# A change to a kernel

A Trainium2 kernel in raw Bass. Each change is traced through the code before it is run; then its result is given, and at the end why.

## The inputs

From the reference program:

~~~python
D_MODEL = 1024
BATCH = 1
SEQ = 256
DEPTH = 1
GRID_W = 64
CTX_LEN = 256
DA_HEADS = 4
DA_HEAD_DIM = 64
DA_V_DIM = 2 * DA_HEAD_DIM
DA_WIDTH = DA_HEADS * DA_V_DIM
HG_HEADS = 4
HG_HEAD_DIM = 128
HG_WIDTH = HG_HEADS * HG_HEAD_DIM
MIX_WIDTH = DA_WIDTH + HG_WIDTH
IN_WIDTH = 3 * DA_WIDTH + 5 * HG_WIDTH
SPLITS = (DA_WIDTH, 2 * DA_WIDTH, 3 * DA_WIDTH, 3 * DA_WIDTH + HG_WIDTH,
          3 * DA_WIDTH + 2 * HG_WIDTH, 3 * DA_WIDTH + 3 * HG_WIDTH, 3 * DA_WIDTH + 4 * HG_WIDTH)
CTX_KV_END = 3 * DA_WIDTH + 3 * HG_WIDTH
CTX_SPLITS = (DA_WIDTH, 2 * DA_WIDTH, 2 * DA_WIDTH + HG_WIDTH, 2 * DA_WIDTH + 2 * HG_WIDTH)
CHUNK = 64
Q_BLOCK = 128
N_EXPERTS = 16
CAPACITY_FACTOR = 2
EXPERT_FF = 1024
ROPE_THETA = 10000.0
NORM_EPS = 1e-6
DEPTH_2 = 2
N_MIXERS = 2
MLA_HEADS = 8
QK_NOPE = 128
QK_ROPE = 64
V_DIM = 128
Q_LORA = 256
KV_LORA = 128
MLA_WIDTH = MLA_HEADS * V_DIM
MLA_IN_WIDTH = Q_LORA + KV_LORA + QK_ROPE + MLA_WIDTH
ROPE_AXIS_DIM = QK_ROPE // 2
def setup_inputs(seed=0):
    out = dict(first_inputs(seed))
    for name, value in second_inputs(seed + 1).items():
        if name != "x":
            out[name + "_2"] = value
    return out
def setup_inputs(seed=0):
    import zlib
    import numpy as np
    out = dict(_drawn_inputs(seed))
    spreads = {}
    factors = {'norm_post_ffn': 3.835,
     'da_lambda_k2': 3.493,
     'ctx_2': 5.718,
     'norm_g_2': 8.0,
     'b_ada_2': 4.955,
     'mla_g_qa_2': 8.0,
     'mla_w_qup_2': 2.975,
     'mla_g_kva_2': 8.0,
     'final_g_2': 2.882}
    for name, (base, spread) in spreads.items():
        noise = np.random.default_rng([zlib.crc32(name.encode()), seed]).standard_normal(out[name].shape)
        drawn = base * np.exp(spread * noise) if base else spread * noise
        out[name] = jnp.asarray(drawn.astype(out[name].dtype))
    for name, factor in factors.items():
        out[name] = (out[name] * factor).astype(out[name].dtype)
    return out
~~~

## The kernel

This version passes the check below. Parts that the changes do not touch are left out, as marked.

~~~python
from contextlib import ExitStack
import numpy as np
import concourse.bass as bass
from concourse import mybir
ALU = mybir.AluOpType
ACT = mybir.ActivationFunctionType
F32 = mybir.dt.float32
U8 = mybir.dt.uint8
AX = mybir.AxisListType.X
P = 128
D = 1024
J = D // P
T = 256
TB = T // P
TN = 512
HEADS = 4
DH = 64
E = 16
CAP = 2 * T // E
# ... lines 20 to 23 left out
NOPE, ROPE, QL, KVL = 128, 64, 256, 128
SLOTS = 6
LATE_SLOTS = 5
EARLY_SLOTS = 4
SLOT = J * TN
# ... lines 29 to 70 left out
    out.append(np.eye(P, dtype=bool))
# ... lines 72 to 75 left out
ROWS = {}
# ... lines 77 to 85 left out
GATE_MODS = [4, 5, 10, 11, 16, 17, 22, 23]
class Steps:
    def __init__(self, eng, own, reached):
        self.eng, self.own, self.reached, self.last = eng, own, reached, None
    def did(self, ins, sem=None):
        s = sem or self.own
        self.reached[s.name] = self.reached.get(s.name, 0) + 1
        ins.then_inc(s, 1)
        self.last = (s, self.reached[s.name])
    def settle(self):
        self.eng.wait_ge(*self.last)
def block_program(nc, a, out):
    ctx = ExitStack()
    with ctx:
        sems = {}
        def sem(name):
            if name not in sems:
                sems[name] = ctx.enter_context(nc.semaphore(name))
            return sems[name]
        def sb(name, n, parts=P, dt=F32):
            return ctx.enter_context(nc.sbuf_tensor(name, [parts, n], dt))
# ... lines 107 to 119 left out
        kT = sb("kT", HEADS * 2 * T)
        vda = sb("vda", 2 * TB * TN)
        gates = sb("gates", 2 * 1024 + 2 * 1040)
        qh = sb("qh", HEADS * T)
        ilat = sb("ilat", TB * TN)
# ... lines 125 to 135 left out
        ident = C("ident")
        bank = [ctx.enter_context(nc.psum_tensor(f"bank{b}", [P, TN], F32)) for b in range(8)]
# ... lines 138 to 141 left out
        turns, used = {}, [0] * 8
        def claim(name, b):
            turns[name] = (b, used[b])
            used[b] += 1
        def pe_take(pe, name):
            b, n = turns[name]
            if n:
                pe.wait_ge(freed[b], n)
            return bank[b]
        def wait_filled(eng, name):
            b, n = turns[name]
            eng.wait_ge(filled[b], n + 1)
            return bank[b]
        def wait_copied(eng, name):
            b, n = turns[name]
            eng.wait_ge(freed[b], n + 1)
        def fills(ins, name):
            ins.then_inc(filled[turns[name][0]], 1)
        def frees(steps, ins, name):
            b, n = turns[name]
            ins.then_inc(freed[b], 1)
            steps.last = (freed[b], n + 1)
        def wtile(w, n0, n=TN):
            return w[:, n0:n0 + n].rearrange("(j p) n -> p j n", p=P)
        w_in = a["w_in"][0]
        stream = []
        def tile(name, src):
            stream.append((name, src))
        def mod_tile(i):
            l, o = divmod((i - 12) * TN, 3 * D)
            tile(("ada", i), wtile(a["w_ada"][0], i * TN) if i < 12 else wtile(a["w_ada_2"][l], o))
        for i in FIRST_MODS:
            mod_tile(i)
        order = iter(COLUMN_MODS)
        for t in (3, None, 4, None, 6, None, 5, None, None, 1, None, None, 0, None, None, None, None, 2, None, 7):
            if t is None:
# ... lines 178 to 186 stand in the diff
        slot_of, turn_of = {}, {}
        slot_uses = [0] * SLOTS
        late = [(("min", 0), wtile(a["mla_w_in_2"][0], 0, 448)),
                (("qup",), a["mla_w_qup_2"][0].rearrange("(j p) n -> p j n", p=P)),
                (("kvup",), a["mla_w_kvup_2"][0].rearrange("(j p) n -> p j n", p=P)),
                (("min", 1), wtile(a["mla_w_in_2"][0], 448)),
                (("min", 2), wtile(a["mla_w_in_2"][0], 960)),
                (("mout", 0), wtile(a["mla_w_out_2"][0], 0)),
                (("mout", 1), wtile(a["mla_w_out_2"][0], TN)),
                (("fin", 0), wtile(a["fno_w_in_2"][0], 0)),
                (("fin", 1), wtile(a["fno_w_in_2"][0], TN)),
                (("fin", 2), wtile(a["fno_w_in_2"][0], 2 * TN)),
                (("fin", 3), wtile(a["fno_w_in_2"][0], 3 * TN)),
                (("fout", 0), wtile(a["fno_w_out_2"][0], 0)),
                (("fout", 1), wtile(a["fno_w_out_2"][0], TN))]
        mod_seq = FIRST_MODS + COLUMN_MODS + GATE_MODS
        mod_turn = {i: k for k, i in enumerate(mod_seq)}
# ... lines 204 to 206 left out
        for i, (name, _) in enumerate(stream):
            place(name, i % EARLY_SLOTS)
        expert_turn0 = list(slot_uses)
        for s in range(SLOTS):
            slot_uses[s] += E
        for i, (name, _) in enumerate(late):
            place(name, i % LATE_SLOTS)
        def last_reader(name):
            kind = name[0]
# ... lines 216 to 227 left out
        def wait_tile(pe, name, j=J, n=TN):
            s = slot_of[name]
            pe.wait_ge(landed[s], 16 * (turn_of[name] + 1))
            return slot_view(s, j, n)
        rows, bias_rows = gates[0:N_ROWS, P:2 * P], gates[0:N_BIAS, 0:P]
        scr = ring[:, EARLY_SLOTS * SLOT:SLOTS * SLOT]
# ... lines 234 to 252 left out
        colof = lambda n: cols[:, ROWS[n][0]:ROWS[n][0] + ROWS[n][1]]
        act_cols = [act32[:, l * 256:(l + 1) * 256].rearrange("p (j m) -> p j m", j=J) for l in range(2)]
        ssq = small[:, 0:8]
        rr = small[:, 8:16]
# ... lines 257 to 262 left out
        cf = small[:, 64:80]
# ... lines 264 to 269 left out
        mc = modc[:, :].rearrange("p (s k j) -> p s k j", k=2, j=J)
        MIX, MIXC, FFN, MLA, MLAC, FNO = range(6)
# ... lines 272 to 348 left out
            lb_turn[0] += 1
        claim_mod(12)
        for b in range(TB):
            pclaim(("g", b))
# ... lines 353 to 358 stand in the diff
                for i in range(2):
                    claim(("s", b, h, i), nq % 4)
                    nq += 1
        nt = 0
        for b in range(TB):
            for h in range(HEADS):
                if h == 0:
                    claim(("o", b), 6 + b)
# ... lines 367 to 380 stand in the diff
        for n in range(2):
            for b in range(TB):
                claim(("y", b, n), 2 * b + n)
        for b in range(TB):
# ... lines 385 to 392 left out
        for e in range(0, E, 2):
            claim(("ST", e), (e // 2) % 4)
        exp_base = list(used)
        for b in range(4):
            used[b] += E
# ... lines 398 to 457 left out
        aTb = [gates[:, 2048 + i * 512:2560 + i * 512] for i in range(2)]
        oda = gates[:, 3072:4096].rearrange("p (b n) -> p b n", b=TB)
        mix = tmpb[:, :].rearrange("p (b d) -> p b d", b=TB)
        mixT = kT[:, :].rearrange("p (j t) -> p j t", j=J)
# ... lines 462 to 468 stand in the diff
        xn = tmpb[:, :].rearrange("p (b d) -> p b d", b=TB)
        h2T = kT[:, :].rearrange("p (j t) -> p j t", j=J)
        router = qh[:, 0:J * E].rearrange("p (j e) -> p j e", j=J)
        logit = smat[:, 0:TB * E].rearrange("p (b e) -> p b e", b=TB)
        aff = smat[:, 64:64 + TB * E].rearrange("p (b e) -> p b e", b=TB)
        pos = smat[:, 128:128 + TB * E].rearrange("p (b e) -> p b e", b=TB)
        affT, work = smat[0:E, 160:416], smat[0:E, 416:672]
# ... lines 476 to 482 stand in the diff
        xin_cur = ilat[:, 0:256].rearrange("p (j c) -> p j c", j=J)
        hmT = ilat[:, 256:512].rearrange("p (j n) -> p j n", j=4)
        s_cur = ilat[:, 512:768]
        hidden_rows = state[:, 512:1024]
# ... lines 487 to 493 left out
        u2T = kT[:, :].rearrange("p (j t) -> p j t", j=J)
# ... lines 495 to 498 left out
        ckv_ctx, kp_ctx = ckv_all[:, T:2 * T], kp_all[:, T:2 * T]
# ... lines 500 to 503 left out
        qrz = vda[:, :].rearrange("p (h t) -> p h t", h=MH)
        gT = tmpb[:, :].rearrange("p (h t) -> p h t", h=MH)
        oT = kT[:, :].rearrange("p (h t) -> p h t", h=MH)
        p2 = [smat[:, i * 512:(i + 1) * 512] for i in range(2)]
        pTs = [x[:, :].rearrange("p (k t) -> p k t", k=4) for x in (ilat, qh)]
        z3 = ctxb[:, :].rearrange("p (b d) -> p b d", b=TB)
        faT = [vda[:, i * 512:(i + 1) * 512] for i in range(4)]
# ... lines 511 to 513 left out
        def modr_of(i):
            if mod_turn[i] % 2:
                return modr1[:, :]
            return gates[:, 3072:3584] if i in GATE_MODS else vda[:, 3 * TN:4 * TN]
# ... lines 518 to 524 left out
        def _(sp):
            sp.dma_start(rows, a["rows"]).then_inc(sem("rows_in"), 16)
            sp.dma_start(bias_rows, a["bias_rows"]).then_inc(sem("rows_in"), 16)
            for i, (name, src) in enumerate(stream):
                if i >= EARLY_SLOTS:
                    wait_filled(sp, last_reader(stream[i - EARLY_SLOTS][0]))
                s = slot_of[name]
                sp.dma_start(slot_view(s, src.shape[1], src.shape[2]), src).then_inc(landed[s], 16)
# ... lines 533 to 538 stand in the diff
                sp.dma_start(slot_view(s, J, TN), expert_src(w, 0, n)).then_inc(landed[s], 16)
            with sp.Fori(1, E) as e:
                for s, (w, n) in enumerate(expert_tiles):
                    b = expert_bank[s]
                    sp.wait_ge(filled[b], e + exp_base[b])
                    sp.dma_start(slot_view(s, J, TN), expert_src(w, e, n)).then_inc(landed[s], 16)
            for i, (name, src) in enumerate(late):
                s = slot_of[name]
                if i < LATE_SLOTS:
                    sp.wait_ge(filled[expert_bank[s]], E + exp_base[expert_bank[s]])
                else:
                    wait_filled(sp, last_reader(late[i - LATE_SLOTS][0]))
                sp.dma_start(slot_view(s, src.shape[1], src.shape[2]), src).then_inc(landed[s], 16)
            for b in range(TB):
                sp.wait_ge(sem("result"), b + 1)
                sp.dma_start(out[0].rearrange("(b p) d -> p b d", p=P)[:, b, :], xr3[:, b, :])\
                  .then_inc(sem("stored"), 16)
            sp.wait_ge(sem("stored"), 16 * TB)
        @block.gpsimd
        def _(pool):
# ... lines 559 to 565 left out
            for i, n in enumerate(("da_lambda_q1", "da_lambda_k1", "da_lambda_q2", "da_lambda_k2")):
# ... lines 567 to 570 left out
            pool.dma_start(scr[:, 5120:5120 + N_MASK], a["mask"]).then_inc(sem("mask_in"), 16)
# ... lines 572 to 574 left out
            pool.dma_start(c2, a["ctx_2"][0].rearrange("(b p) d -> p b d", p=P)).then_inc(sem("ctx2_in"), 16)
# ... lines 576 to 584 left out
            wait_copied(pool, ("ST", E - 2))
            with pool.Fori(0, E) as e:
                pool.wait_ge(filled[0], e + exp_base[0])
                pool.tensor_copy(xin_cur, xin_all[:, :, bass.ds(e * CAP, CAP)]).then_inc(sem("tokens"), 1)
# ... lines 589 to 595 left out
        def _(pe):
# ... lines 597 to 600 left out
            def turn_chunks(name, src, g):
                o = pe_take(pe, name)
                for jj in range(4):
                    j = 4 * g + jj
                    ins = pe.transpose(o[:, jj * P:(jj + 1) * P], src[:, j * P:(j + 1) * P], ident)
                fills(ins, name)
# ... lines 607 to 656 left out
            def tokens_out(name, w, x, b, n=TN, n0=0):
                o = pe_take(pe, name)
                fills(sum_of(o[:, 0:n], [(x[:, j, b * P:(b + 1) * P], w[:, j, n0:n0 + n]) for j in range(J)]), name)
# ... lines 660 to 749 left out
            for b in range(TB):
                o = pe_take(pe, ("oh", b))
                for h in range(HEADS):
# ... lines 753 to 756 left out
                    ins = sum_of(o[:, hs], [
                        (smat[:, c:c + P], ilat[:, b * TN + h * P:b * TN + (h + 1) * P]),
                        (XFB[:, (1 - b) * TN + h * P:(1 - b) * TN + (h + 1) * P],
                         ilat[:, (1 - b) * TN + h * P:(1 - b) * TN + (h + 1) * P]),
                        (QF_[:, c:c + P], sf),
                        (QB_[:, c:c + P], sbk)])
                fills(ins, ("oh", b))
            mod_step(12)
            w = wait_tile(pe, ("in", 7))
            for b in range(TB):
                tokens_out(("g", b), w, hT3, b)
            for s, (x, last) in enumerate(((q3, ("q",)), (k3, ("k",)))):
                for n in range(2):
# ... lines 770 to 774 left out
                    o = pe_take(pe, ("rot", s, n))
# ... lines 776 to 778 left out
                    fills(ins, ("rot", s, n))
            pe.wait_ge(sem("roped"), 1)
            def da_scores(b, h):
                for i in range(2):
# ... lines 783 to 788 stand in the diff
            da_scores(*da[0])
            for n, (b, h) in enumerate(da):
                if n + 1 < len(da):
                    da_scores(*da[n + 1])
                mod_product(GATE_MODS[n])
                pe.wait_ge(sem("a_ready"), n + 1)
                o = pe_take(pe, ("aT", b, h))
                for k in range(4):
                    ins = pe.transpose(o[:, k * P:(k + 1) * P], pbuf[2 * (n % 2)][:, k * P:(k + 1) * P], ident)
                fills(ins, ("aT", b, h))
                wait_copied(pe, ("aT", b, h))
                o = pe_take(pe, ("o", b)) if h == 0 else bank[turns[("o", b)][0]]
                ins = sum_of(o[:, h * P:(h + 1) * P],
                             [(aTb[n % 2][:, k * P:(k + 1) * P], v3[:, k, h * P:(h + 1) * P]) for k in range(4)])
# ... lines 803 to 825 stand in the diff
                    turn_chunks(("mixT", b, g), mix[:, b, :], g)
            for b in range(TB):
                for g in range(2):
                    wait_copied(pe, ("mixT", b, g))
            for n in range(2):
                w = wait_tile(pe, ("out", n))
                for b in range(TB):
                    tokens_out(("y", b, n), w, mixT, b)
            for b in range(TB):
                pe.wait_ge(sem("x1_normed"), b + 1)
                for g in range(2):
                    turn_chunks(("x1T", b, g), xn[:, b, :], g)
            pe.wait_ge(sem("h2_ready"), 1)
            pe.wait_ge(sem("router_in"), 16)
            for b in range(TB):
                o = pe_take(pe, ("logit", b))
                fills(sum_of(o[:, 0:E], [(h2T[:, j, b * P:(b + 1) * P], router[:, j, :]) for j in range(J)]),
                      ("logit", b))
            pe.wait_ge(sem("aff_ready"), 1)
            o = pe_take(pe, ("affT",))
            for b in range(TB):
                ins = pe.transpose(o[0:E, b * P:(b + 1) * P], aff[:, b, :], ident)
            fills(ins, ("affT",))
            pe.wait_ge(sem("rank_ready"), 1)
            o = pe_take(pe, ("posT",))
            for b in range(TB):
                ins = pe.transpose(o[:, b * E:(b + 1) * E], work[:, b * P:(b + 1) * P], ident[0:E, 0:E])
            fills(ins, ("posT",))
            pe.wait_ge(sem("onehot_ready"), 1)
            for j in range(J):
# ... lines 856 to 869 stand in the diff
                pe_take(pe, ("f", k // 2, k % 2))
                ins = pe.matmul(bank[4 + k][:, :], zeros[:, 0:P], zeros[:, P:P + TN], start=True, stop=False)
            ins.then_inc(sem("scattered"), 1)
            def expert(e, last):
# ... lines 874 to 878 left out
                for j in range(J):
                    for t in range(4):
                        ins = pe.matmul(bank[0][32 * t:32 * t + 32, :], xin_cur[:, j, :], w[t][:, j, :],
# ... lines 882 to 885 left out
                for k in range(4):
                    ins = pe.transpose(bank[1][:, k * P:(k + 1) * P], hidden_rows[:, k * P:(k + 1) * P], ident)
                ins.then_inc(filled[1], 1)
                pe.wait_ge(freed[1], e + (exp_base[1] + 1))
                for n in range(2):
                    pe.wait_ge(landed[4 + n], (e + (expert_turn0[4 + n] + 1)) * 16)
                    pe.wait_ge(freed[2 + n], e + exp_base[2 + n])
                    for c in range(2):
                        for q in range(4):
                            k = 2 * q + c
                            ins = pe.matmul(bank[2 + n][32 * q:32 * q + 32, :],
# ... lines 897 to 933 left out
            wq = wait_tile(pe, ("qup",), 2, MH * (NOPE + ROPE))
            wkv = wait_tile(pe, ("kvup",), 1, MH * (NOPE + KVL))
# ... lines 936 to 1043 left out
        def _(act):
            st = Steps(act, sem("act_step"), reached)
            def root_inverse(c0, n, width, signal, pairs=False):
                st.settle()
                if pairs:
                    for i in range(n):
                        st.did(act.activation(ssq[:, c0 + i:c0 + i + 1], ssq[:, c0 + 2 * i:c0 + 2 * i + 1],
                                              ACT.Identity, bias=ssq[:, c0 + 2 * i + 1:c0 + 2 * i + 2]))
                        st.settle()
                st.did(act.activation(lnb[:, c0:c0 + n], ssq[:, c0:c0 + n], ACT.Ln, bias=epsc, scale=1.0 / width))
                st.settle()
                st.did(act.activation(rr[:, c0:c0 + n], lnb[:, c0:c0 + n], ACT.Exp, scale=-0.5), sem(signal))
            def square(src, c, n=None):
                n = n or src.shape[1]
                st.did(act.activation(junk[:, 0:n], src, ACT.Square, accum_out=ssq[:, c:c + 1]))
                st.settle()
            act.wait_ge(sem("eps_set"), 1)
            wait_copied(act, "rows")
            st.did(act.activation(ecol[:, 0:32], cols[:, 0:32], ACT.Exp, scale=-1.0), sem("exp_c"))
# ... lines 1063 to 1073 left out
            def take_mod(i):
                k = mod_turn[i]
                if k >= 2:
                    p = mod_seq[k - 2]
                    wait_filled(act, ("gt" if p in GATE_MODS else "modT", p))
# ... lines 1079 to 1085 left out
            for j in range(J):
                ins = act.activation(hT3[:, j, T:2 * T], hT3[:, j, T:2 * T], ACT.Identity,
                                     bias=mc[:, MIXC, 0, j:j + 1], scale=mc[:, MIXC, 1, j:j + 1])
                st.did(ins, sem("hTc_ready")) if j == J - 1 else st.did(ins)
            act.wait_ge(sem("lb_shift"), 1)
            st.did(act.activation(lbt[:, 0:16], lbt[:, 0:16], ACT.Exp), sem("lb_exp"))
            act.wait_ge(sem("lbrow_shift"), 1)
            for l in range(2):
                st.did(act.activation(lbrow[l][:, :], lbrow[l][:, :], ACT.Exp), sem("lbrow_exp"))
            act.wait_ge(sem("lam_dot"), 1)
            st.did(act.activation(cf[:, 0:2], cf[:, 0:2], ACT.Exp), sem("lam_exp"))
            for d in range(2):
# ... lines 1098 to 1107 left out
                st.did(act.activation(ebuf[d], kg[d], ACT.Ln), sem("lf_ready"))
                act.wait_ge(sem("fc_ready"), d + 1)
                st.did(act.activation(lfc[d], kc[d], ACT.Ln), sem("lfc_ready"))
# ... lines 1111 to 1126 left out
            def decays(lo, hi):
                for k in range(lo, hi):
                    act.wait_ge(sem("distance"), k + 1)
                    st.did(act.activation(ebuf[k % 2], ebuf[k % 2], ACT.Exp), sem("decay"))
# ... lines 1131 to 1160 left out
            st.did(act.activation(KFB[:, 0:TN], KFB[:, 0:TN], ACT.Exp))
            st.did(act.activation(QB_, QB_, ACT.Exp), sem("end_decay"))
            take_mod(COLUMN_MODS[10])
            for b in range(2 * TB):
                o = wait_filled(act, ("v", b))
                frees(st, act.activation(v3[:, b, :], o[:, :], ACT.Copy), ("v", b))
                if b == 1:
                    take_mod(COLUMN_MODS[11])
            for d in range(2):
                o = wait_filled(act, ("cross", d))
                frees(st, act.activation(XFB[:, d * TN:(d + 1) * TN], o[:, :], ACT.Copy), ("cross", d))
            for b in range(TB):
                o = wait_filled(act, ("oh", b))
                for h in range(HEADS):
                    square(o[:, h * P:(h + 1) * P], 4 * b + h)
            root_inverse(0, 8, P, "rstd_oh")
            st.settle()
            for b in range(TB):
                o = wait_filled(act, ("g", b))
                st.did(act.activation(gb[:, b * TN:(b + 1) * TN], o[:, :], ACT.Exp, scale=-1.0), sem("gb_exp"))
            da = [(b, h) for b in range(TB) for h in range(HEADS)]
            def da_exp(n):
                b, h = da[n]
                if n >= 2:
                    wait_filled(act, ("aT",) + da[n - 2])
                for i in range(2):
                    act.wait_ge(sem("da_max"), 2 * n + i + 1)
                    o = bank[turns[("s", b, h, i)][0]]
# ... lines 1189 to 1225 stand in the diff
                    frees(st, act.activation(mixT[:, 4 * g:4 * g + 4, b * P:(b + 1) * P],
                                             o[:, :].rearrange("p (j t) -> p j t", j=4), ACT.Copy), ("mixT", b, g))
            def branch_norm(tag, signal, before):
                if before is not None:
                    act.wait_ge(*before)
                for b in range(TB):
                    for n in range(2):
                        o = wait_filled(act, (tag, b, n))
                        square(o[:, :], 2 * b + n)
                st.settle()
                for b in range(TB):
                    st.did(act.activation(ssum[:, b:b + 1], ssq[:, 2 * b:2 * b + 1], ACT.Identity,
                                          bias=ssq[:, 2 * b + 1:2 * b + 2]))
                st.settle()
                st.did(act.activation(lnb[:, 0:2], ssum[:, 0:2], ACT.Ln, bias=epsc, scale=1.0 / D))
                st.settle()
                st.did(act.activation(rr[:, 0:2], lnb[:, 0:2], ACT.Exp, scale=-0.5), sem(signal))
                st.settle()
            def residual_norm(k):
                for b in range(TB):
                    act.wait_ge(sem("x_updated"), TB * k + b + 1)
                    square(xr3[:, b, :], 4 + b)
                    root_inverse(4 + b, 1, D, "rstd_x")
# ... lines 1249 to 1258 left out
            for b in range(TB):
                act.wait_ge(sem("logit_max"), b + 1)
                frees(st, act.activation(aff[:, b, :], bank[turns[("logit", b)][0]][:, 0:E], ACT.Exp,
                                         bias=mx[:, b:b + 1], accum_out=rs[:, b:b + 1]), ("logit", b))
            for j in range(1, J, 2):
                o = wait_filled(act, ("xin", j))
                frees(st, act.activation(xin_all[:, j, :], o[:, :], ACT.Identity, bias=mc[:, FFN, 0, j:j + 1],
                                         scale=mc[:, FFN, 1, j:j + 1]), ("xin", j))
# ... lines 1267 to 1269 left out
            with act.Fori(0, E) as e:
                act.wait_ge(filled[0], e + (exp_base[0] + 1))
                act.activation(eg, bank[0][0:64, :], ACT.Exp, scale=-1.0).then_inc(sem("gate_exp"), 1)
# ... lines 1273 to 1276 left out
                act.activation(yb[0], bank[2][:, :], ACT.Copy).then_inc(freed[2], 1)
# ... lines 1278 to 1301 left out
            for m in range(MH // 2):
                o = wait_filled(act, ("g2", m))
                st.did(act.activation(tmpb[:, m * TN:(m + 1) * TN], o[:, :], ACT.Exp, scale=-1.0), sem("g2_exp"))
            ml = [(h, b) for h in range(MH) for b in range(TB)]
            def mla_exp(n):
# ... lines 1307 to 1309 left out
                frees(st, act.activation(p2[n % 2], bank[turns[("s2",) + ml[n]][0]][:, :], ACT.Exp,
                                         bias=mx[:, n % 2:n % 2 + 1], scale=(NOPE + ROPE) ** -0.5,
# ... lines 1312 to 1324 left out
            for m in range(MH // 2):
                o = wait_filled(act, ("fg", m))
                st.did(act.activation(gates[:, m * TN:(m + 1) * TN], o[:, :], ACT.Exp, scale=-1.0), sem("fg_exp"))
# ... lines 1328 to 1332 left out
        def _(dve):
            st = Steps(dve, sem("dve_step"), reached)
            def step(ins, signal=None):
                st.did(ins, sem(signal) if signal else None)
# ... lines 1337 to 1564 left out
                step(dve.tensor_tensor(mix[:, b, TN:2 * TN], mix[:, b, TN:2 * TN], g_, ALU.mult), "oh_normed")
# ... lines 1566 to 1595 left out
            def gate_rows(n):
                i, half = n // 2, n % 2
                o = wait_filled(dve, ("gt", GATE_MODS[n]))
                cs = slice(half * TN, (half + 1) * TN)
                frees(st, dve.tensor_tensor(G[i][:, cs], o[:, :], G[i][:, cs], ALU.add), ("gt", GATE_MODS[n]))
# ... lines 1601 to 1606 stand in the diff
                if n:
# ... lines 1608 to 1613 stand in the diff
                step(dve.reciprocal(cf[:, c:c + 2], rs[:, c:c + 2]))
                st.settle()
                step(dve.tensor_tensor(cf[:, 4 + c:5 + c], cf[:, c + 1:c + 2], lamc, ALU.mult))
                st.settle()
                step(dve.tensor_scalar(pbuf[c + 1], pbuf[c + 1], cf[:, 4 + c:5 + c], None, ALU.mult))
                st.settle()
                step(dve.scalar_tensor_tensor(pbuf[c], pbuf[c], cf[:, c:c + 1], pbuf[c + 1], ALU.mult, ALU.add),
                     "a_ready")
                if h == HEADS - 1:
                    dve.wait_ge(sem("rstd_o"), b + 1)
                    o = bank[turns[("o", b)][0]]
                    for i in range(HEADS):
                        ins = dve.scalar_tensor_tensor(mix[:, b, i * P:(i + 1) * P], o[:, i * P:(i + 1) * P],
                                                       rr[:, 4 * b + i:4 * b + i + 1], subln[:, :], ALU.mult, ALU.mult)
                        frees(st, ins, ("o", b)) if i == HEADS - 1 else step(ins)
                    st.settle()
                    step(dve.memset(cf[:, 8:9], 0.0), "mix_ready")
            gate_rows(len(da) - 1)
            def affine(x, s, signal, n=T):
# ... lines 1633 to 1657 stand in the diff
                    dve.wait_ge(sem("rstd_y"), norm)
                for b in range(TB):
                    for n in range(2):
                        o = wait_filled(dve, (tag, b, n))
                        cs = slice(n * TN, (n + 1) * TN)
                        if norm:
                            ins = dve.scalar_tensor_tensor(xn[:, b, cs], o[:, :], rr[:, b:b + 1], G[i][:, cs],
# ... lines 1665 to 1670 left out
            def normalise(k, signal):
                for b in range(TB):
                    dve.wait_ge(sem("rstd_x"), TB * k + b + 1)
                    step(dve.tensor_scalar(xn[:, b, :], xr3[:, b, :], rr[:, 4 + b:5 + b], None, ALU.mult), signal)
            def turned_in(tag, x, s, signal):
# ... lines 1676 to 1678 left out
                affine(x, s, signal)
# ... lines 1680 to 1682 left out
            for b in range(TB):
                o = wait_filled(dve, ("logit", b))
                step(dve.tensor_reduce(mx[:, 4 + b:5 + b], o[:, 0:E], AX, ALU.max))
# ... lines 1686 to 1689 left out
            step(dve.reciprocal(cf[:, 0:2], rs[:, 0:2]))
            st.settle()
            for b in range(TB):
                step(dve.tensor_scalar(aff[:, b, :], aff[:, b, :], cf[:, b:b + 1], None, ALU.mult),
                     "aff_ready" if b else None)
            o = wait_filled(dve, ("affT",))
            frees(st, dve.tensor_copy(affT, o[0:E, 0:T]), ("affT",))
            st.settle()
            for r in range(CAP // 8):
                src = affT if r == 0 else work
                step(dve.max(top8, src))
                st.settle()
                step(dve.match_replace(work, top8, src, -1.0))
# ... lines 1703 to 1709 left out
            frees(st, dve.tensor_copy(smat[:, 128:128 + TB * E], o[:, 0:TB * E]), ("posT",))
            st.settle()
            rank = C("rank").rearrange("p (a c) -> p a c", a=1).broadcast_to([P, E, CAP])
            wide = lambda x: x.rearrange("p (e c) -> p e c", c=1).broadcast_to([P, E, CAP])
            for b in range(TB):
# ... lines 1715 to 1723 stand in the diff
                                            mc[:, FFN, 0, j:j + 1], ALU.mult, ALU.add), ("xin", j))
            hidden = sem("hidden_step")
            with dve.Fori(0, E) as e:
                dve.wait_ge(sem("gate_exp"), e + 1)
# ... lines 1728 to 1731 left out
                dve.tensor_tensor(eg, eg, bank[0][0:64, :], ALU.mult).then_inc(hidden, 1)
                dve.wait_ge(hidden, e * 3 + 3)
                dve.tensor_tensor(hm, eg, bank[0][64:P, :], ALU.mult).then_inc(freed[0], 1)
                dve.wait_ge(filled[3], e + (exp_base[3] + 1))
                dve.tensor_copy(yb[1], bank[3][:, :]).then_inc(freed[3], 1)
# ... lines 1737 to 1740 left out
            for b in range(TB):
                o = bank[turns[("pa", b)][0]]
                step(dve.tensor_scalar(cqn[:, b, :], o[:, 0:QL], rr[:, b:b + 1], None, ALU.mult))
                step(dve.tensor_scalar(kvl[:, b, :], o[:, QL:QL + KVL], rr[:, 2 + b:3 + b], None, ALU.mult))
                frees(st, dve.tensor_copy(kpl[:, b, :].rearrange("p (a n) -> p a n", a=2),
                                          o[:, QL + KVL:448].rearrange("p (a n) -> p a n", a=1)
                                          .broadcast_to([P, 2, ROPE])), ("pa", b))
            st.settle()
            step(dve.memset(cf[:, 8:9], 0.0), "lat_normed")
# ... lines 1750 to 1754 left out
            step(dve.tensor_scalar(ckv_all[:, 0:T], o[:, 0:T], colof("g_kva"), None, ALU.mult))
# ... lines 1756 to 1857 left out
~~~

## The check

Each version is built for the chip and then run in the instruction-level simulator with its race detector on. The run must end, and the outputs must be finite and agree with the reference within bounds. A version can fail by a data race, a semaphore race, a deadlock, NaN or inf, wrong values, a read of memory that it has not written, or a refusal by the build. The simulator fills memory that was never written with NaN and refuses most reads of bytes that still belong to an earlier tile.

## Change 1, to the kernel above

~~~diff
--- before.py
+++ after.py
@@ -178,9 +178,10 @@
                 mod_tile(next(order))
             else:
                 tile(("in", t), wtile(w_in, t * TN))
-        for i in GATE_MODS:
+        for n, i in enumerate(GATE_MODS):
+            if n == 4:
+                tile(("kvctx",), wtile(a["mla_w_in_2"][0], QL, KVL + ROPE))
             mod_tile(i)
-        tile(("kvctx",), wtile(a["mla_w_in_2"][0], QL, KVL + ROPE))
         for n in range(2):
             tile(("out", n), wtile(a["w_out"][0], n * TN))
         n_early = len(stream)
@@ -353,6 +354,8 @@
         for s in range(2):
             for n in range(2):
                 pclaim(("rot", s, n))
+        context_work = [(), (("c2T", 0, 0),), (("c2T", 0, 1),), (("c2T", 1, 0),), (("c2T", 1, 1),),
+                        (("kvc", 0),), (("kvc", 1),), (("kvcT",), ("kpcT",))]
         nq = 0
         for b in range(TB):
             for h in range(HEADS):
@@ -367,14 +370,9 @@
                 claim(("aT", b, h), 4 + nt % 2)
                 claim(("mod", GATE_MODS[nt]), 7 - b)
                 claim(("gt", GATE_MODS[nt]), 7 - b)
+                for name in context_work[nt]:
+                    claim(name, 7 - b)
                 nt += 1
-        for b in range(TB):
-            for g in range(2):
-                claim(("c2T", b, g), 4 + (2 * b + g) % 4)
-        for b in range(TB):
-            claim(("kvc", b), 4 + b)
-        claim(("kvcT",), 6)
-        claim(("kpcT",), 7)
         for b in range(TB):
             for g in range(2):
                 claim(("mixT", b, g), 4 + (2 * b + g) % 4)
@@ -462,7 +460,7 @@
         G = [hT[:, i * D:(i + 1) * D] for i in range(4)]
         post_norm = (state, state1)
         c2 = ctxb[:, :].rearrange("p (b d) -> p b d", b=TB)
-        uT = vda[:, :].rearrange("p (j t) -> p j t", j=J)
+        uT = scr[:, 5120:7168].rearrange("p (j t) -> p j t", j=J)
         kvn = qT[:, 0:256].rearrange("p (b n) -> p b n", b=TB)
         kvn2 = qT[:, 512:768].rearrange("p (b n) -> p b n", b=TB)
         rtmp = gates[:, 3072:4096]
@@ -476,7 +474,10 @@
         top8 = smat[0:E, 672:680]
         onehot = vda[:, 0:TB * E * CAP].rearrange("p (b e c) -> p b e c", b=TB, e=E)
         onehot2 = vda[:, 0:TB * E * CAP].rearrange("p (b n) -> p b n", b=TB)
-        weighted = vda[:, 1024:1024 + TB * E * CAP].rearrange("p (b e c) -> p b e c", b=TB, e=E)
+        weighted_parts = [(0, kT[:, 0:2048]), (8, vda[:, 1024:2048]), (12, ilat[:, :])]
+        def weighted_of(part):
+            e0, x = part
+            return e0, x.rearrange("p (b e q c) -> p b e q c", b=TB, q=4, c=CAP)
         xin_all = gates[:, 0:4096].rearrange("p (j n) -> p j n", j=J)
         s_all = pair[:, :]
         sall3 = s_all[:, :].rearrange("p (e t) -> p e t", e=E)
@@ -533,6 +534,8 @@
             for s in (4, 5, 0, 1, 2, 3):
                 if s == EARLY_SLOTS:
                     sp.wait_ge(sem("scratch_done"), 1)
+                if s == EARLY_SLOTS + 1:
+                    wait_filled(sp, ("kvc", TB - 1))
                 if s < EARLY_SLOTS:
                     wait_filled(sp, last_reader([n for n, _ in stream if slot_of[n] == s][-1]))
                 w, n = expert_tiles[s]
@@ -783,6 +786,22 @@
                     o = pe_take(pe, ("s", b, h, i))
                     fills(pe.matmul(o[:, :], qz[i][:, h * T + b * P:h * T + (b + 1) * P], k3[:, h, :],
                                     start=True, stop=True), ("s", b, h, i))
+            def context_product(kind, b=None, g=None):
+                if kind == "c2T":
+                    pe.wait_ge(sem("c2_normed"), b + 1)
+                    turn_chunks(("c2T", b, g), c2[:, b, :], g)
+                elif kind == "kvc":
+                    w = wait_tile(pe, ("kvctx",), J, KVL + ROPE)
+                    for g in range(2):
+                        wait_copied(pe, ("c2T", b, g))
+                    tokens_out(("kvc", b), w, uT, b, KVL + ROPE)
+                else:
+                    pe.wait_ge(sem("kvc_normed"), TB)
+                    o = pe_take(pe, (kind,))
+                    for b in range(TB):
+                        src = kvn[:, b, 0:KVL] if kind == "kvcT" else kvn2[:, b, :]
+                        ins = pe.transpose(o[:, b * P:(b + 1) * P], src, ident)
+                    fills(ins, (kind,))
             da = [(b, h) for b in range(TB) for h in range(HEADS)]
             for b in range(2 * TB):
                 wait_copied(pe, ("v", b))
@@ -803,23 +822,8 @@
                 if h == HEADS - 1:
                     fills(ins, ("o", b))
                 mod_gate(GATE_MODS[n])
-            for b in range(TB):
-                pe.wait_ge(sem("c2_normed"), b + 1)
-                for g in range(2):
-                    turn_chunks(("c2T", b, g), c2[:, b, :], g)
-            w = wait_tile(pe, ("kvctx",), J, KVL + ROPE)
-            pe.wait_ge(sem("c2_ready"), 1)
-            for b in range(TB):
-                tokens_out(("kvc", b), w, uT, b, KVL + ROPE)
-            pe.wait_ge(sem("kvc_normed"), 1)
-            o = pe_take(pe, ("kvcT",))
-            for b in range(TB):
-                ins = pe.transpose(o[:, b * P:(b + 1) * P], kvn[:, b, 0:KVL], ident)
-            fills(ins, ("kvcT",))
-            o = pe_take(pe, ("kpcT",))
-            for b in range(TB):
-                ins = pe.transpose(o[:, b * P:(b + 1) * P], kvn2[:, b, :], ident)
-            fills(ins, ("kpcT",))
+                for name in context_work[n]:
+                    context_product(*name)
             for b in range(TB):
                 pe.wait_ge(sem("mix_ready"), b + 1)
                 for g in range(2):
@@ -856,14 +860,15 @@
                 o = pe_take(pe, ("xin", j))
                 fills(sum_of(o[:, :], [(xn[:, b, j * P:(j + 1) * P], onehot2[:, b, :]) for b in range(TB)]),
                       ("xin", j))
-            pe.wait_ge(sem("weighted_ready"), 1)
             for e in range(0, E, 2):
+                k = 0 if e < 8 else 1 if e < 12 else 2
+                e0, x = weighted_of(weighted_parts[k])
+                pe.wait_ge(sem("weighted_ready"), k + 1)
                 o = pe_take(pe, ("ST", e))
                 for i in range(2):
                     for b in range(TB):
-                        for q in range(4):
-                            ins = pe.matmul(o[32 * q:32 * q + 32, (2 * i + b) * P:(2 * i + b + 1) * P],
-                                            weighted[:, b, e + i, :], ident, start=True, stop=True)
+                        ins = pe.transpose(o[:, (2 * i + b) * P:(2 * i + b + 1) * P],
+                                           x[:, b, e + i - e0].rearrange("p q c -> p (q c)"), ident)
                 fills(ins, ("ST", e))
             pe.wait_ge(sem("zeros_set"), 1)
             for k in range(4):
@@ -1189,37 +1194,41 @@
                     c = (2 * n + i) % 4
                     frees(st, act.activation(pbuf[c], o[:, :], ACT.Exp, bias=mx[:, c:c + 1], scale=DH ** -0.5,
                                              accum_out=rs[:, c:c + 1]), ("s", b, h, i))
+            act.wait_ge(sem("ctx2_in"), 16)
+            act.wait_ge(sem("oh_normed"), TB)
+            for b in range(TB):
+                square(c2[:, b, :], b)
+            root_inverse(0, 2, D, "rstd_c2")
+            st.settle()
+            def take_context(kind, b=None, g=None):
+                if kind == "c2T":
+                    o = wait_filled(act, ("c2T", b, g))
+                    for jj in range(4):
+                        j = 4 * g + jj
+                        ins = act.activation(uT[:, j, b * P:(b + 1) * P], o[:, jj * P:(jj + 1) * P], ACT.Identity,
+                                             bias=mc[:, MLAC, 0, j:j + 1], scale=mc[:, MLAC, 1, j:j + 1])
+                        frees(st, ins, ("c2T", b, g)) if jj == 3 else st.did(ins)
+                elif kind == "kvc":
+                    o = wait_filled(act, ("kvc", b))
+                    square(o[:, 0:KVL], b)
+                    root_inverse(b, 1, KVL, "rstd_kvc")
+                    st.settle()
+            act.wait_ge(sem("scratch_done"), 1)
             da_exp(0)
             for n, (b, h) in enumerate(da):
                 if n + 1 < len(da):
                     da_exp(n + 1)
+                for name in (context_work[n - 1] if n else ()):
+                    take_context(*name)
                 take_mod(GATE_MODS[n])
                 o = wait_filled(act, ("aT", b, h))
                 frees(st, act.activation(aTb[n % 2], o[:, :], ACT.Copy), ("aT", b, h))
                 if h == HEADS - 1:
-                    if b == 0:
-                        act.wait_ge(sem("oh_normed"), TB)
                     o = wait_filled(act, ("o", b))
                     for i in range(HEADS):
                         square(o[:, i * P:(i + 1) * P], 4 * b + i)
                     root_inverse(4 * b, 4, P, "rstd_o")
                     st.settle()
-            act.wait_ge(sem("ctx2_in"), 16)
-            act.wait_ge(sem("mix_ready"), TB)
-            for b in range(TB):
-                square(c2[:, b, :], b)
-            root_inverse(0, 2, D, "rstd_c2")
-            st.settle()
-            for b in range(TB):
-                for g in range(2):
-                    o = wait_filled(act, ("c2T", b, g))
-                    frees(st, act.activation(uT[:, 4 * g:4 * g + 4, b * P:(b + 1) * P],
-                                             o[:, :].rearrange("p (j t) -> p j t", j=4), ACT.Copy), ("c2T", b, g))
-            for b in range(TB):
-                o = wait_filled(act, ("kvc", b))
-                square(o[:, 0:KVL], b)
-            root_inverse(0, 2, KVL, "rstd_kvc")
-            st.settle()
             for b in range(TB):
                 for g in range(2):
                     o = wait_filled(act, ("mixT", b, g))
@@ -1601,6 +1610,25 @@
                 if i < 2:
                     st.settle()
                     step(dve.tensor_tensor(G[i][:, cs], G[i][:, cs], post_norm[i][:, cs], ALU.mult))
+            def take_context(kind, b=None):
+                if kind == "kvc":
+                    dve.wait_ge(sem("rstd_kvc"), b + 1)
+                    o = bank[turns[("kvc", b)][0]]
+                    step(dve.tensor_scalar(kvn[:, b, :], o[:, 0:KVL], rr[:, b:b + 1], None, ALU.mult))
+                    frees(st, dve.tensor_copy(kvn2[:, b, :].rearrange("p (a n) -> p a n", a=2),
+                                              o[:, KVL:KVL + ROPE].rearrange("p (a n) -> p a n", a=1)
+                                              .broadcast_to([P, 2, ROPE])), ("kvc", b))
+                    st.settle()
+                    step(dve.memset(cf[:, 8:9], 0.0), "kvc_normed")
+                elif kind == "kvcT":
+                    o = wait_filled(dve, ("kvcT",))
+                    frees(st, dve.tensor_scalar(ckv_ctx, o[:, 0:T], colof("g_kva"), None, ALU.mult), ("kvcT",))
+                elif kind == "kpcT":
+                    o = wait_filled(dve, ("kpcT",))
+                    frees(st, dve.tensor_copy(kp_ctx, o[:, 0:T]), ("kpcT",))
+            dve.wait_ge(sem("rstd_c2"), 1)
+            for b in range(TB):
+                step(dve.tensor_scalar(c2[:, b, :], c2[:, b, :], rr[:, b:b + 1], None, ALU.mult), "c2_normed")
             dve.wait_ge(sem("post_in"), 16 * 6)
             da_max(0)
             for n, (b, h) in enumerate(da):
@@ -1608,6 +1636,8 @@
                     gate_rows(n - 1)
                 if n + 1 < len(da):
                     da_max(n + 1)
+                if n and context_work[n - 1] and context_work[n - 1][0][0] == "kvc":
+                    take_context("kvc", context_work[n - 1][0][1])
                 wait_copied(dve, ("s", b, h, 0))
                 wait_copied(dve, ("s", b, h, 1))
                 c = (2 * n) % 4
@@ -1633,25 +1663,8 @@
                 for j in range(J):
                     step(dve.tensor_scalar(x[:, j, :], x[:, j, :], mc[:, s, 1, j:j + 1], mc[:, s, 0, j:j + 1],
                                            ALU.mult, ALU.add), signal if j == J - 1 else None)
-            dve.wait_ge(sem("rstd_c2"), 1)
-            for b in range(TB):
-                step(dve.tensor_scalar(c2[:, b, :], c2[:, b, :], rr[:, b:b + 1], None, ALU.mult), "c2_normed")
-            wait_copied(dve, ("c2T", 1, 0))
-            wait_copied(dve, ("c2T", 1, 1))
-            affine(uT, MLAC, "c2_ready")
-            dve.wait_ge(sem("rstd_kvc"), 1)
-            for b in range(TB):
-                o = bank[turns[("kvc", b)][0]]
-                step(dve.tensor_scalar(kvn[:, b, :], o[:, 0:KVL], rr[:, b:b + 1], None, ALU.mult))
-                frees(st, dve.tensor_copy(kvn2[:, b, :].rearrange("p (a n) -> p a n", a=2),
-                                          o[:, KVL:KVL + ROPE].rearrange("p (a n) -> p a n", a=1)
-                                          .broadcast_to([P, 2, ROPE])), ("kvc", b))
-            st.settle()
-            step(dve.memset(cf[:, 8:9], 0.0), "kvc_normed")
-            o = wait_filled(dve, ("kvcT",))
-            frees(st, dve.tensor_scalar(ckv_ctx, o[:, 0:T], colof("g_kva"), None, ALU.mult), ("kvcT",))
-            o = wait_filled(dve, ("kpcT",))
-            frees(st, dve.tensor_copy(kp_ctx, o[:, 0:T]), ("kpcT",))
+            take_context("kvcT")
+            take_context("kpcT")
             step(dve.memset(hidden_rows[64:P], 0.0))
             def add_branch(tag, i, k, norm):
                 if norm:
@@ -1715,9 +1728,15 @@
                 step(dve.tensor_tensor(onehot[:, b], wide(pos[:, b, :]), rank, ALU.is_equal),
                      "onehot_ready" if b else None)
             st.settle()
-            for b in range(TB):
-                step(dve.tensor_tensor(weighted[:, b], onehot[:, b], wide(aff[:, b, :]), ALU.mult),
-                     "weighted_ready" if b else None)
+            for part in weighted_parts:
+                e0, x = weighted_of(part)
+                ne = x.shape[2]
+                for b in range(TB):
+                    hot = onehot[:, b, e0:e0 + ne].rearrange("p e (a c) -> p e a c", a=1)\
+                        .broadcast_to([P, ne, 4, CAP])
+                    af = aff[:, b, e0:e0 + ne].rearrange("p (e a c) -> p e a c", a=1, c=1)\
+                        .broadcast_to([P, ne, 4, CAP])
+                    step(dve.tensor_tensor(x[:, b], hot, af, ALU.mult), "weighted_ready" if b else None)
             for j in range(0, J, 2):
                 o = wait_filled(dve, ("xin", j))
                 frees(st, dve.tensor_scalar(xin_all[:, j, :], o[:, :], mc[:, FFN, 1, j:j + 1],
~~~

### Trace

1. Hunks, in order.
- `stream`: `("kvctx",)` moves between the fourth and fifth gate tiles; slots rotate by `i % EARLY_SLOTS`.
- Claims: `context_work`; c2T, kvc, kvcT and kpcT move from banks 4-7 to bank `7 - b`.
- `uT`: from `vda` to `scr[:, 5120:7168]`.
- `weighted`: three parts, in `kT`, `vda[:, 1024:2048]` and `ilat`.
- SP: the slot 5 expert load waits for `("kvc", 1)`.
- PE: `context_product` is defined, called inside the attention loop, and the old block goes.
- PE: ST uses transposes, with `weighted_ready` at 1, 2, 3.
- ACT: c2 statistics come before the loop; the affine is folded into the uT copy; kvc statistics are per block; `scratch_done` is awaited.
- DVE: c2 is normalised before the loop, kvc handled inside, kvcT/kpcT after; weighted products are four-dimensional.

2. Stream. The order is g0 g1 g2 g3 kvctx g4 g5 g6 g7 out0 out1. If kvctx takes slot x, then g4, g5, g6 take x+1, x+2, x+3 and g7 takes x. PE uses g5 and then kvctx at n=5, g6 and then kvctx at n=6, g7 at n=7. The g7 load waits for kvctx's last reader. That function's body is left out; its natural value ("kvc", 1) is filled at PE n=6, before g7 is wanted. The tiles g4 to g6 were queued earlier, so SP is not blocked ahead of them. The tile count is unchanged, so each slot's total is unchanged too.

3. Can the bank turns deadlock? For n=0..3 bank 7 runs mod, gt, context, while o0 is in 6. For n=4..7 bank 6 runs mod, gt, context, while o1 is in 7.
- n=1: PE fills gt1, then `("c2T",0,0)` waits for gt1 to be freed. DVE frees it in `gate_rows(1)`, at the top of its n=2 trip, before `da_max(3)`. PE then issues scores 3, ACT does `da_exp(3)`, then `take_context(c2T,0,0)`, and bank 7 reaches mod2. PE issues scores 3 ahead of `mod_product`, so no cycle forms.
- n=4: `o = pe_take(("o",1))` needs c2T(1,0) freed. ACT frees it in trip 4 before the aT copy on which PE already waited. Mod4 in bank 6 needs o0 freed, which DVE does at the end of trip 3.
- n=5: kvc0 waits for gt5, freed at DVE trip 6. ACT trip 6 does `da_exp(7)`, then the square and `rstd_kvc` = 1. DVE trip 6 does `da_max(7)`, then `wait_ge(rstd_kvc, 1)`, then frees. PE's `mod_product(G6)` waits on that free, and scores 7 came earlier.
- n=6: kvc1 is handled by ACT and DVE in trip 7, with `rstd_kvc` = 2 and `kvc_normed` = 2.
- n=7: kvcT waits for `kvc_normed` 2 and gt7. The latter is freed by `gate_rows(len(da) - 1)` after the DVE loop, followed directly by `take_context("kvcT")`. kpcT takes bank 6 after that free. The turns close in claim order.

4. Does kvn overwrite live queries? `kvn` and `kvn2` lie in `qT`, and the location of `qz` is left out. DVE writes kvn first in trip 6, after `da_max(7)`, which needs the last score products. Even if `qz` aliases `qT`, all its reads precede the write. The suspicion closes on the order of `da_max(n + 1)` ahead of `take_context`.

5. uT. `scr` begins at slot 4, so 5120:7168 lies within slot 5 (4096:8192). The mask lived there; ACT waits for `scratch_done` before any uT write, the same signal that used to admit the slot 5 DMA. SP now waits for kvc1 filled before loading slot 5, and kvc0 and kvc1 are the printed readers. PE reads uT after `wait_copied` of both halves for its b; each free sits on the jj=3 activation, last of four on a strict FIFO queue. Could `scratch_done` come only after attention? The printed post-loop DVE lines have no such signal; its producer is left out.

6. The affine on ACT. The old form was x * mc[1] + mc[0]; the new one uses `bias=mc[..0]`, `scale=mc[..1]`, which the Trainium skill's ScalarE page gives as func(scale * in + bias). The same value results. Is mc MLAC ready? c2T is filled only after DVE's `c2_normed`, so every earlier DVE write is ordered ahead through PE. The mc writer itself is left out.

7. Shared small columns. The c2 statistics overwrite rr[0:2], which held rstd_oh; `act.wait_ge(sem("oh_normed"), TB)` now precedes them. DVE reads rr[0:2] for c2 before `da_max(0)`, so ACT's rr[0:4] write at n=3 is later. DVE reads that at the end of trip 3; the kvc0 write of rr[0] is in ACT trip 6, after `da_exp(7)`, behind `da_max(7)`. The second o uses rr[4:8], apart from rr[1]. cf[8] is untouched by cf[c:c+2] and cf[4+c], c being 0 or 2.

8. Can the start hang? ACT finishes `gb_exp`, then waits for `ctx2_in` and `oh_normed`; DVE raises `oh_normed` before its loop and then waits for `rstd_c2`. There is no cycle on the printed lines. The wait ahead of the pool's c2 DMA is left out, as is where `junk` lives now that the 1024-wide square comes earlier.

9. Weighted sizes. One expert takes 2*4*32 = 256 columns; kT 2048 gives 8, vda 1024 gives 4, ilat 1024 gives 4: experts 0-7, 8-11, 12-15. Onehot stays in vda 0:1024. Operands are [128, ne, 4, 32], three free dimensions. Is that legal for a two-input op? The Trainium skill's DVE operand page names the layout s3s3d3, three 3-D patterns; a [P, 1] pointer being taken per partition suggests the partition count is separate, so three free dimensions fit. Zero steps were already used by `wide`.

10. Who still reads kT and ilat? kT held h2T, last read by the logit products, which precede aff, rank and onehot. ilat held the i values, read by the `oh` products long before. After that, `xin_cur` in ilat is written by the pool only after `wait_copied(pool, ("ST", E - 2))`, which covers the e=12 and e=14 transposes. hmT and s_cur belong to the expert work that follows.

11. ST values. The old code put weighted[:, b, e, c] at row 32q+c. The transpose of [p, (q c)] puts the same value in the same row for q=0..3. e=8 gives k=1, e0=8; e=14 gives k=2, e0=12, index 2 and 3 of 4. Increments come at b=1 of each part, three in all, against waits 1, 2, 3. The output is fp32, 128 columns each, one 2 KiB bank, with nothing accumulating.

12. Weighing. No fault was reached. The riskiest new accesses are the kvn writes into `qT` during attention, closed by `da_max(7)` preceding them, and uT in slot 5, closed by `wait_filled(sp, ("kvc", TB - 1))`. The remaining doubt is in left-out lines: the producer of `scratch_done`, the wait before the c2 DMA, and `junk`. A pass is expected.

Verdict before the run: it passes the check (chance of passing: 83 in 100).

### Result

The version passed the check.

## Why change 1 passed

A near version deadlocked:

~~~text
DeadlockException: Deadlock detected!
simulate(): machine quiescent with 49 timeline(s) still parked — deadlock:
  core 0 I-111: parked on SemWait { wait: SyncWait { sync_type: semaphore, id: 107, ant_name: Some("filled7"), wait_mode: sem_ge_imm, wait_value: Some(15), wait_reg: None }, receive_overhead_ns: 0 }
  core 0 I-1212: parked on SemWait { wait: SyncWait { sync_type: semaphore, id: 115, ant_name: Some("freed7"), wait_mode: sem_ge_imm, wait_value: Some(14), wait_reg: None }, receive_overhead_ns: 29 }
[cut]
~~~

From that version to this one:

~~~diff
--- before.py
+++ after.py
@@ -1219,7 +1219,7 @@
                 if n + 1 < len(da):
                     da_exp(n + 1)
-                take_mod(GATE_MODS[n])
                 for name in (context_work[n - 1] if n else ()):
                     take_context(*name)
+                take_mod(GATE_MODS[n])
                 o = wait_filled(act, ("aT", b, h))
                 frees(st, act.activation(aTb[n % 2], o[:, :], ACT.Copy), ("aT", b, h))
~~~

The easiest place to break was bank `7 - b`, where the context items of trip n-1 are claimed after `("gt", GATE_MODS[n-1])` and, while b stays the same, before `("mod", GATE_MODS[n])`. On those trips PE's next `mod_product` therefore cannot take the bank until the context item is freed. At n=4 the next claim in bank 7 is `("o", 1)` instead, and no gate product follows the last items. For a c2T item only ACT frees it, in `take_context(*name)`. The passing code runs that call before `take_mod(GATE_MODS[n])`, so PE gets the bank and then fills the mod product for which ACT waits.

The near version has the two calls swapped. `context_work[0]` is empty, so the first trip to meet this is n=2. There `take_mod(GATE_MODS[2])` wants the mod product (that wait is in its left-out lines), PE waits for c2T(0, 0) to be freed, and ACT would free it only after `take_mod`.

The message fits. `wait_filled` asks for n + 1 and `pe_take` for n, so `filled7` >= 15 and `freed7` >= 14 are the same turn, 14, of bank 7. The message prints no engine names, so the pairing of `freed7` with PE, and the trip, are likely rather than printed. The deciding rule comes from the code: the engine that frees turn n-1 of a bank must free it before it waits for turn n to be filled.

The trace in hindsight. The forecast was right. Step 3 decided it: "ACT does `da_exp(3)`, then `take_context(c2T,0,0)`, and bank 7 reaches mod2" is the order that the near version breaks, although the step never quotes `take_mod` as the wait that makes it necessary. 

Steps 2, 3, 4, 5, 6 and 8 rested partly on left-out lines: `last_reader`, the bodies of `mod_product` and `mod_gate`, the `da_max` body, the producer of `scratch_done`, the writer of `mc`, and the wait before the c2 load. Step 5 also took ACT's FIFO queue as enough for the three earlier uT writes.

The pass settles these doubts for the simulator, `junk` and the four-dimensional operands of step 9 included; it does not settle them for the chip.

To carry over. When work is interleaved into a loop that shares a PSUM bank by turns, list each bank's claims in order. Check that the engine that frees a turn does so before it waits for a later turn of that bank to be filled.
